# A change to a kernel

A Trainium2 kernel in raw Bass. Each change is traced through the code before it is run; then its result is given, and at the end why.

## The inputs

From the reference program:

~~~python
D_MODEL = 1024
BATCH = 1
SEQ = 512
DEPTH = 1
CTX_LEN = 256
GRID_W = 64
F_GROUPS = 4
F_GROUP_DIM = 128
F_DIM = F_GROUPS * F_GROUP_DIM
NQK_HEADS = 4
NV_HEADS = 8
DK = 128
DV = 128
QK_DIM = NQK_HEADS * DK
V_DIM = NV_HEADS * DV
QKV_DIM = 2 * QK_DIM + V_DIM
CONV_K = 3
CHUNK = 64
BETA_OFF = QKV_DIM
A_OFF = BETA_OFF + 2 * NV_HEADS
GDN_IN_COLS = A_OFF + 2 * NV_HEADS
Z_OFF = GDN_IN_COLS
F_OFF = Z_OFF + V_DIM
GA_OFF = F_OFF + F_DIM
GB_OFF = GA_OFF + D_MODEL
IN_COLS = GB_OFF + D_MODEL
N_EXPERTS = 32
TOP_K = 4
D_EXPERT = D_MODEL
SWIGLU_ALPHA = 1.702
SWIGLU_LIMIT = 7.0
MOE_BLOCK = 128
EPS = 1e-6
DEPTH_2 = 2
HEAD_DIM = 64
NA_HEADS = 4
SW_HEADS = 6
SW_KV_HEADS = 2
AX_HEADS = 6
AX_KV_HEADS = 2
MIX_WIDTH = (NA_HEADS + SW_HEADS + AX_HEADS) * HEAD_DIM
NA_WIN_ROWS = 8
NA_WIN_COLS = 16
SW_RADIUS = 128
BLOCK = 128
T5_BUCKETS = 32
T5_MAX_DIST = 128
ROPE_THETA = 10000.0
FFN_HIDDEN = ((8 * D_MODEL + 3 * 256 - 1) // (3 * 256)) * 256
IN_WIDTH = sum(IN_SPLITS)
def setup_inputs(seed=0):
    out = dict(first_inputs(seed))
    for name, value in second_inputs(seed + 1).items():
        if name != "x":
            out[name + "_2"] = value
    return out
def setup_inputs(seed=0):
    import zlib
    import numpy as np
    out = dict(_drawn_inputs(seed))
    spreads = {}
    factors = {'ctx': 8.0,
     'c_ctx': 8.0,
     'norm1_g': 3.558,
     'gdn_norm_g': 5.773,
     'b_router': 5.091,
     'b_gate': 8.0,
     'b_up': 8.0,
     'b_down': 8.0,
     'g_attn_2': 8.0,
     'rpb_na_2': 7.161,
     'sink_sw_2': 8.0,
     't5_table_2': 8.0,
     'gq_ax_2': 8.0,
     'gk_ax_2': 8.0,
     'g_group_2': 8.0,
     'g_ffn_2': 8.0,
     'g_final_2': 5.451}
    for name, (base, spread) in spreads.items():
        noise = np.random.default_rng([zlib.crc32(name.encode()), seed]).standard_normal(out[name].shape)
        drawn = base * np.exp(spread * noise) if base else spread * noise
        out[name] = __import__('jax').numpy.asarray(drawn.astype(out[name].dtype))
    for name, factor in factors.items():
        out[name] = (out[name] * factor).astype(out[name].dtype)
    return out
~~~

## The kernel

This version passes the check below. Parts that the changes do not touch are left out, as marked.

~~~python
from contextlib import ExitStack
import numpy as np
import concourse.bass as bass
from concourse import mybir
F32 = mybir.dt.float32
F32R = mybir.dt.float32r
I32 = mybir.dt.int32
U32 = mybir.dt.uint32
ACT = mybir.ActivationFunctionType
ALU = mybir.AluOpType
AX = mybir.AxisListType
P = 128
D = 1024
KD = D // P
SEQ = 512
NT = SEQ // P
CTX = 256
NC = CTX // P
GRID_W = 64
ROWS = SEQ // GRID_W
EPS = 1e-6
BANK = 512
NQK, NV, DH = 4, 8, 128
QKV = (2 * NQK + NV) * DH
BA_OFF, BA = QKV, 4 * NV
Z_OFF = QKV + BA
F_OFF = Z_OFF + NV * DH
NG = 4
GA_OFF = F_OFF + NG * P
GB_OFF = GA_OFF + D
NE, TOPK = 32, 4
# ... lines 32 to 37 left out
NA_H, SW_H, AX_H, KV_H = 4, 6, 6, 2
# ... lines 39 to 46 left out
        self.hi, self.lo = hi, lo
    def __getitem__(self, at):
        return Pair(self.hi[at], self.lo[at])
def pair(make, name, shape):
    return Pair(make(name + "_hi", shape, F32R), make(name + "_lo", shape, F32R))
def matmul3(nc, out, lhs, rhs, start, stop):
    nc.tensor.matmul(out, lhs.hi, rhs.hi, start=start, stop=False)
    nc.tensor.matmul(out, lhs.hi, rhs.lo, start=False, stop=False)
    return nc.tensor.matmul(out, lhs.lo, rhs.hi, start=False, stop=stop)
class Shared:
    pass
class Stage:
    def __init__(self, nc, name, sems, rings=(), pool_dma=()):
        self.nc, self.name, self.sems, self.rings, self.pool_dma = nc, name, sems, rings, pool_dma
    def __enter__(self):
        self.stack = ExitStack()
        self.handles = []
        def sem(label):
            h = self.nc.alloc_semaphore(f"{self.name}_{label}", num=FIRST_SEM + len(self.handles))
            self.handles.append(h)
            return h
        made = {label: sem(label) for label in self.sems}
        for ring, n in self.rings:
            made[ring] = [sem(f"{ring}{i}") for i in range(n)]
        for label, n in self.pool_dma:
            made[label] = [self.nc.alloc_semaphore(f"{self.name}_{label}{i}") for i in range(n)]
            if n == 1:
                made[label] = made[label][0]
        self.s = made
        return self
    def sb(self, name, shape, dtype=F32):
        return self.stack.enter_context(self.nc.sbuf_tensor(f"{self.name}_{name}", shape, dtype))
    def block(self):
        self.blk = self.stack.enter_context(ExitStack())
        return self.blk.enter_context(self.nc.Block())
    def __exit__(self, *exc):
        if exc[0] is not None:
            return False
        self.blk.close()
        self.nc.all_engine_barrier(sems_to_clear=range(FIRST_SEM, FIRST_SEM + len(self.handles)))
        for h in self.handles:
            self.nc.release_semaphore(h)
        self.stack.close()
        return False
def mod_stage(nc, g, I, C):
    R, RAW, RP = 2, 5, 3
    HK = KD // 2
    n = 2 * D // BANK
    w_mod, b_mod = I["w_mod"][0], I["b_mod"][0]
    with Stage(nc, "m1", ["small", "silu", "shi", "slo", "fold", "cols", "colsa", "colsb", "free", "done", "hi", "lo", "zero", "x"], [("w", RAW)], [("norms", 1)]) as st:
# ... lines 97 to 99 left out
        fold = st.sb("fold", [4, 1])
# ... lines 101 to 103 left out
        WP = pair(st.sb, "WP", [P, RP, HK, BANK])
# ... lines 105 to 109 left out
        def _(sp):
            def half(i):
# ... lines 112 to 176 left out
                    nc.vector.tensor_tensor(WP.lo[:, i % RP], W[:, i % RAW], WP.hi[:, i % RP].bitcast(F32), ALU.subtract).then_inc(s["lo"], 1)
# ... lines 178 to 211 left out
        self.sources, self.at, self.mod_at, self.mods = [], [], [], mods
# ... lines 213 to 264 left out
class ModUnits:
    sems = ["bred", "bout"]
    def __init__(self, nc, g, units):
# ... lines 268 to 270 left out
        steps = [2 if u in (2, 5) else 1 for _, u in units]
        self.before = [sum(steps[:i]) for i in range(len(steps) + 1)]
# ... lines 273 to 277 left out
        self.acc = st.sb("bacc", [P, 2, D]) if acc is None else acc
        self.na = self.acc.shape[1]
    def accumulate(self, dve, ring, stream, i):
# ... lines 281 to 285 left out
        acc = self.acc[:, q % self.na]
        if self.units[q][1] not in (2, 5):
            piece = piece.rearrange("p (m k) -> p k m", k=KD)
            acc = acc.rearrange("p (k m) -> p k m", k=KD)
# ... lines 290 to 339 left out
def norm_stage(nc, g, name, src, tiles, gain, shift, dst, rows_out=None, begin=None, load=None, known=False, ahead=None, then=None):
    T = tiles * P
    F = 4
    split = isinstance(dst, Pair)
    with Stage(nc, name, ["sq", "rt", "rs", "xn", "tr", "full", "hia", "hid", "lo", "st", "ah"]) as st:
        s = st.s
        junk = st.sb("junk", [P, D])
        ss = st.sb("ss", [P, tiles])
        rt = g.root if known else st.sb("rt", [P, tiles])
# ... lines 349 to 395 left out
                    nc.vector.tensor_tensor(dst.lo[:, k, :], full[:, k % F, 0:T], dst.hi[:, k, :].bitcast(F32), ALU.subtract).then_inc(s["lo"], 1)
# ... lines 397 to 408 left out
        def _(sp):
# ... lines 410 to 414 left out
            if rows_out is not None:
                rows = rows_out.rearrange("(t p) d -> p t d", p=P)
# ... lines 417 to 419 left out
                sp.wait_ge(s["st"], 16 * tiles)
# ... lines 421 to 427 left out
        self.bias = st.sb("nsb", [P, NT])
        self.half = st.sb("nsh", [P, NT])
# ... lines 430 to 452 left out
class TileNorm(TileRoots):
    sems = TileRoots.sems + ["nxn", "ntr", "nfa", "nfd", "nhi", "nlo"]
    HALF = KD // 2
# ... lines 456 to 502 left out
        for i, (at, part) in enumerate(((self.high(t), full[:, self.HALF:KD, :]), (self.low(t), full[:, 0:self.HALF, :]))):
# ... lines 504 to 563 left out
def linear_stage(nc, g, name, lhs, kc, tiles, nchunks, who, evac, stream, following=None, extra=None, after=None, residual=None, side=None,
# ... lines 565 to 570 left out
    with Stage(nc, name, ["piece", "mm", "hi", "done", "act", "dve", "ex", "after", "t", "sq", "ah"] + (mods.sems if mods else []) + side.sems + (norm.sems if norm else [])) as st:
        s = st.s
        own, pre = int(first is not None), stream.pre
        WP = pair(st.sb, "WP", [P, RP - own, 2, BANK])
# ... lines 575 to 597 left out
                eng.wait_ge(s["mm"], (c + 1) * tiles)
# ... lines 599 to 788 left out
class SumColumns(Side):
# ... lines 790 to 808 left out
    def act(self, act, p):
        if p == self.end:
            for n, t, k0 in self.parts():
                act.wait_ge(self.s["ytr"], n + 1)
                self.nc.scalar.copy(self.dst.hi[:, k0:k0 + 4, t * P:(t + 1) * P], self.bank(n)).then_inc(self.s["yhi"], 1)
    def dve(self, dve, p):
        if p == self.end:
            for n, t, k0 in self.parts():
                at = (slice(None), slice(k0, k0 + 4), slice(t * P, (t + 1) * P))
                dve.wait_ge(self.s["yhi"], n + 1)
# ... lines 819 to 825 stand in the diff
    T = CTX + SEQ
    HALF = T // 2
# ... lines 828 to 844 stand in the diff
            nonlocal at
            at += n
            return flat[0:rows, at - n:at]
        Wb = part(KD * BA).rearrange("p (k n) -> p k n", n=BA)
        al = part(H2)
        dt = part(H2)
        xa, ab, ex, ln, dif = [part(NCH * H2).rearrange("p (c n) -> p c n", n=H2) for _ in range(5)]
        ea = part(H2)
        rp = part(LAYERS * P, LL).rearrange("p (l n) -> p l n", n=P)
        tb = part(SW_H, 32)
# ... lines 855 to 875 stand in the diff
            sp.dma_start(al, I["a_log"][0].rearrange("(o a) h -> o (a h)", o=1).to_broadcast([P, H2])).then_inc(s["row"], 16)
            sp.dma_start(dt, I["dt_bias"][0].rearrange("(o a) h -> o (a h)", o=1).to_broadcast([P, H2])).then_inc(s["row"], 16)
            for c in range(R, NCH2):
                sp.wait_ge(s["lo"], (c - R + 1) * 2)
                sp.dma_start(W[:, c % R], wv[:, :, c * 2 * P:(c + 1) * 2 * P]).then_inc(s["w"][c % R], 16)
                if c == 2:
                    sp.dma_start(g.selrow[:, :, :], I["t_selrow"]).then_inc(s["sel"], 16)
        @blk.gpsimd
        def _(pool):
            nc.gpsimd.memset(rp, 0.0).then_inc(s["z"], 1)
            pool.dma_start(tb, I["t5_table_2"]).then_inc(s["rows"], 16)
            pool.dma_start(hot, I["t_t5hot"]).then_inc(s["rows"], 16)
# ... lines 888 to 891 left out
            pool.wait_ge(s["rows"], 16 * 5)
            pool.sem_inc(s["t5"], 1)
            for l in range(LAYERS):
                pool.dma_start(scratch.pad[l], rp[:, l, :]).then_inc(s["rows"], 16)
            pool.wait_ge(s["rows"], 16 * 7)
            pool.wait_ge(s["t5add"], 1)
            pool.dma_start(scratch.rb, rb).then_inc(s["rows"], 16)
            for l in range(LAYERS):
                pool.dma_start(scratch.padrep[l], scratch.pad[l].rearrange("(o r) n -> o (r n)", o=1).to_broadcast([GRID_W, LL * P])).then_inc(s["rows"], 16)
            pool.wait_ge(s["rows"], 16 * 10)
            pool.dma_start(scratch.rbrep, scratch.rb.rearrange("(o h) n -> o (h n)", o=1).to_broadcast([P, SW_H * RB])).then_inc(s["rows"], 16)
            pool.wait_ge(s["rows"], 16 * 11)
# ... lines 904 to 910 stand in the diff
            last.then_inc(s["tw"], 1)
            for m in range(NM):
                o = m % SL
                pe.wait_ge(s["lo"], m + 1)
# ... lines 915 to 941 stand in the diff
                    pe.wait_ge(s["v"], 6)
                    for d in range(2):
                        h = slice(d * NV, (d + 1) * NV)
                        nc.tensor.matmul(gcp[:, :, h], g.cum[:, d, :], g.lg[:, :, h], start=True, stop=True)
                    nc.tensor.matmul(gep, g.ones[:, :], g.lg[:, :, :], start=True, stop=True).then_inc(s["gmm"], 1)
                if m == 8:
                    pe.wait_ge(s["gc"], 1)
                    pe.wait_ge(s["a"], 7)
                    for c in range(4):
                        last = nc.tensor.transpose(g.PS[0:H2, 7, c * P:(c + 1) * P], g.cols[:, 1, c, :], g.ident[:, :])
                    last.then_inc(s["gtr"], 1)
                if m == 10:
                    pe.wait_ge(s["gt"], 1)
                    for c in range(4, NCH):
                        last = nc.tensor.transpose(g.PS[0:H2, 7, (c - 4) * P:(c - 3) * P], g.cols[:, 1, c, :], g.ident[:, :])
                    last.then_inc(s["gtr"], 1)
                if 3 <= m < 3 + NQ:
                    q = m - 3
# ... lines 960 to 969 stand in the diff
                    if n == 0:
# ... lines 971 to 987 stand in the diff
                c = m // 2
                if c < R:
                    act.wait_ge(g.early, 64)
                else:
                    act.wait_ge(s["w"][c % R], 16 * (c // R))
                if m >= RP:
                    act.wait_ge(s["mm"], m - RP + 1)
                nc.scalar.copy(WP.hi[:, m % RP], W[:, c % R, :, (m % 2) * P:(m % 2 + 1) * P]).then_inc(s["hi"], 1)
            split(0)
            split(1)
            act.wait_ge(s["zero"], 2)
            act.wait_ge(s["cw"], 1)
            for m in range(NM + 1):
                if m + 2 < NM:
                    split(m + 2)
                if m == 1:
                    act.wait_ge(s["bmm"], 1)
                    nc.scalar.copy(baT[:, CTX:T], bax).then_inc(s["bt"], 1)
                    nc.scalar.copy(baT[:, 0:CTX], bac).then_inc(s["bt"], 1)
                if m < NM:
                    o, b = m % SL, m % 2
                    bx, bc = g.PS[:, 2 * o, :], g.PS[:, 2 * o + 1, 0:CTX]
                    w = cw[:, 4 * NM + m:4 * NM + m + 1]
                    act.wait_ge(s["mm"], m + 1)
                    if m >= 2:
# ... lines 1013 to 1033 stand in the diff
                    act.wait_ge(s["a"], 2)
                    nc.scalar.activation(ln, ex, ACT.Ln, bias=g.onecol[:, 0:1]).then_inc(s["a"], 1)
                    nc.scalar.activation(ea, al, ACT.Exp).then_inc(s["a"], 1)
                if m == 7:
                    act.wait_ge(s["gc"], 1)
                    act.wait_ge(s["a"], 3)
                    nc.scalar.activation(ex, g.cols[:, 1], ACT.Exp).then_inc(s["a"], 1)
                    act.wait_ge(s["v"], 7)
                    nc.scalar.activation(g.cols[:, 3], dif, ACT.Exp).then_inc(s["a"], 1)
                    nc.scalar.activation(g.cols[:, 4], gep, ACT.Exp).then_inc(s["a"], 1)
# ... lines 1044 to 1052 stand in the diff
        @blk.vector
        def _(dve):
            def split(m):
                dve.wait_ge(s["hi"], m + 1)
                nc.vector.tensor_tensor(WP.lo[:, m % RP], W[:, (m // 2) % R, :, (m % 2) * P:(m % 2 + 1) * P], WP.hi[:, m % RP].bitcast(F32),
                                        ALU.subtract).then_inc(s["lo"], 1)
            def scale(n):
                dve.wait_ge(s["bc"], n + 1)
                nc.vector.tensor_tensor(scaled(n), scaled(n), g.PS[:, scale_bank(n), 0:HALF], ALU.mult).then_inc(s["nrm"], 1)
# ... lines 1062 to 1081 stand in the diff
                b = m % 2
                if m + 2 < NM:
                    split(m + 2)
# ... lines 1085 to 1091 stand in the diff
                    dve.wait_ge(s["a"], 4)
                    nc.vector.tensor_scalar(xa, xa, 0.0, None, ALU.max).then_inc(s["v"], 1)
                    dve.wait_ge(s["v"], 3)
                    nc.vector.tensor_tensor(xa, xa, ln, ALU.add).then_inc(s["v"], 1)
                    dve.wait_ge(s["v"], 4)
                    nc.vector.tensor_tensor(xa, xa, ea[:, None, :].to_broadcast([P, NCH, H2]), ALU.mult).then_inc(s["v"], 1)
                    dve.wait_ge(s["v"], 5)
                    nc.vector.tensor_scalar(g.lg[:, :, :], xa, -1.0, None, ALU.mult).then_inc(s["v"], 1)
                    dve.wait_ge(s["t5mm"], 1)
                    nc.vector.tensor_tensor(rb, g.PS[0:SW_H, 7, :], mk, ALU.add).then_inc(s["t5add"], 1)
                if m == 7:
                    dve.wait_ge(s["gmm"], 1)
                    nc.vector.tensor_copy(g.cols[:, 1], gcp).then_inc(s["gc"], 1)
                    dve.wait_ge(s["gc"], 1)
                    nc.vector.tensor_tensor(dif, gep, g.cols[:, 1], ALU.subtract).then_inc(s["v"], 1)
                if m == 9:
                    dve.wait_ge(s["a"], 5)
                    nc.vector.scalar_tensor_tensor(out=g.cols[:, 2], in0=ex, scalar=-1.0, in1=g.cols[:, 0], op0=ALU.mult, op1=ALU.mult)
                if m >= 12:
                    scale(2 * (m - 12))
                    scale(2 * (m - 12) + 1)
                dve.wait_ge(s["pad"], m + 1)
                ax = acc[:, b, CTX:].rearrange("p (r c) -> p r c", c=GRID_W)
# ... lines 1115 to 1121 stand in the diff
                    kind = "x" if out is ax else "c"
                    if kind in seen:
                        dve.wait_ge(s["tap"], seen[kind])
                    ins = nc.vector.scalar_tensor_tensor(out=out, in0=inp, scalar=w, in1=out, op0=ALU.mult, op1=ALU.add)
                    if q == len(mixed) - 1:
                        ins.then_inc(s["con"], 1)
                    else:
                        ins.then_inc(s["tap"], 1)
                        n += 1
                        seen[kind] = n
# ... lines 1132 to 1139 stand in the diff
def scan_stage(nc, g, qkvT, oacc, uT, kept, sums, ybuf):
    STEPS = [(i, NC - 1 - i) for i in range(NC)] + [(i, 2 * NC + NT - 1 - i) for i in range(NC, NC + NT)]
    NSTEP, TOP = len(STEPS), LEVELS - 1
    BT = [(b, b // 2, b % 2) for b in range(4)]
    PAIRS, W2, SIDE, HP = range(4), 2 * P, NV * P, P // 2
    B4 = [P, 4, P]
    with Stage(nc, "sc", ["ld", "ldq", "abs", "e", "er", "kk", "kq", "L", "A1", "A2", "qd", "bv", "p0", "xm", "x0", "lm",
                          "pP", "pm", "pX", "x", "pT", "tv", "ta", "tb", "ks", "r", "u", "us", "o", "oe", "kv", "S"], pool_dma=[("back", 2)]) as st:
        s = st.s
        T, B, Q, L1, X2, Pm = [st.sb(name, [P, 4, 4, P]) for name in ("T", "B", "Q", "L", "X", "Pm")]
# ... lines 1150 to 1186 left out
        def rows(n, d):
# ... lines 1188 to 1217 left out
        def _(pool):
            def part(n, lv):
                at = TOP * n + lv - 1
                for q in PAIRS:
                    if lv == 1:
                        pool.wait_ge(s["L"], 16 * n + 8 + 2 * q + 2)
                    if at >= 4:
                        pool.wait_ge(s["pP"], 4 * (at - 4) + q + 1)
                    nc.gpsimd.tensor_tensor(alike(Lm(n, lv, q), lv), straight(L(n), q, lv), alike(level_mask(lv), lv), ALU.mult).then_inc(s["lm"], 1)
# ... lines 1227 to 1485 left out
def by_token_stage(nc, g, qkvT, uT, kept, sums):
    with Stage(nc, "bt", ["tr", "act", "dve"]) as st:
        s = st.s
        blk = st.block()
        NCH = NC + NT
# ... lines 1491 to 1504 left out
        def _(pe):
            for n, (c, q) in enumerate(groups):
                if n >= 8:
                    pe.wait_ge(s["dve"] if n % 2 else s["act"], (n - 8) // 2 + 1)
                for j in range(4):
                    last = nc.tensor.transpose(g.PS[:, n % 8, j * P:(j + 1) * P], qkvT[:, NQK + 4 * q + j, c * P:(c + 1) * P], g.ident[:, :])
                last.then_inc(s["tr"], 1)
        @blk.scalar
        def _(act):
            for n in range(0, len(groups), 2):
                act.wait_ge(s["tr"], n + 1)
                nc.scalar.copy(place(n), g.PS[:, n % 8, :].rearrange("p (j n) -> p j n", n=P)).then_inc(s["act"], 1)
        @blk.vector
        def _(dve):
            for n in range(1, len(groups), 2):
                dve.wait_ge(s["tr"], n + 1)
# ... lines 1521 to 1527 stand in the diff
        CS = st.sb("CS", [P, 2 * P])
        CL = st.sb("CL", [P, 4, HALF_SEQ])
        half = st.sb("half", [P, NG, HALF_SEQ])
        sg = st.sb("sg", [P, NG, 2, HALF_SEQ])
        middle = st.sb("middle", [P, NG, P])
        sq = st.sb("sq", [P, 2, NV, DH])
# ... lines 1534 to 1539 stand in the diff
        SUM_COS, DIF_SIN, SUM_SIN, DIF_COS = range(4)
        FEAT = {SUM_COS: slice(0, P), DIF_COS: slice(0, P), SUM_SIN: slice(P, 2 * P), DIF_SIN: slice(P, 2 * P)}
        @blk.sync
        def _(sp):
            wv = w_in.rearrange("(p k) n -> p k n", k=KD)
            for gr in range(NG):
                sp.dma_start(W[:, gr], wv[:, :, F_OFF + gr * P:F_OFF + (gr + 1) * P]).then_inc(s["w"][gr], 16)
            sp.dma_start(CS[:, :], dft_feat).then_inc(s["cs"], 16)
            sp.dma_start(CL[:, :, :], dft_seq).then_inc(s["cl"], 16)
            following.begin(sp, g.ring)
            for dst, src in rows:
# ... lines 1551 to 1591 left out
        def _(act):
            def upper(gr):
                act.wait_ge(s["mm"], gr + 1)
                nc.scalar.copy(half[:, gr, :], g.PS[:, gr, HALF_SEQ:SEQ]).then_inc(s["half"], 1)
            def gather(gr):
                act.wait_ge(s["g"], gr + 1)
                nc.scalar.copy(G[:, gr], g.PS[:, 4 + gr, :].rearrange("p (a n) -> p a n", n=P)).then_inc(s["ga"], 1)
            def high(gr):
                act.wait_ge(s["o"], gr + 1)
                nc.scalar.copy(FT.hi[:, gr, :].rearrange("p (m e) -> p e m", e=2), g.PS[:, gr, :].rearrange("p (e m) -> p e m", e=2)).then_inc(s["oh"], 1)
            for gr in range(NG):
                act.wait_ge(s["w"][gr], 16)
                nc.scalar.copy(WP.hi[:, gr], W[:, gr]).then_inc(s["hi"], 1)
            for t in range(NT):
# ... lines 1606 to 1614 stand in the diff
            upper(2)
            gather(1)
            high(0)
            upper(3)
            gather(2)
# ... lines 1620 to 1624 left out
        def _(dve):
            def folds(gr):
                dve.wait_ge(s["half"], gr + 1)
                nc.vector.tensor_tensor(sg[:, gr, 0, :], g.PS[:, gr, 0:HALF_SEQ], half[:, gr, :], ALU.add).then_inc(s["sg"], 1)
                nc.vector.tensor_tensor(sg[:, gr, 1, :], g.PS[:, gr, 0:HALF_SEQ], half[:, gr, :], ALU.subtract).then_inc(s["sg"], 1)
# ... lines 1630 to 1635 left out
                nc.vector.tensor_copy(fold[:, gr, 1, 0:1], sg[:, gr, 1, QUARTER:QUARTER + 1]).then_inc(s["fold"], 1)
            def low(gr):
                dve.wait_ge(s["oh"], gr + 1)
                nc.vector.tensor_tensor(FT.lo[:, gr, :].rearrange("p (m e) -> p e m", e=2), g.PS[:, gr, :].rearrange("p (e m) -> p e m", e=2),
                                        FT.hi[:, gr, :].rearrange("p (m e) -> p e m", e=2).bitcast(F32), ALU.subtract)
            for gr in range(NG):
                dve.wait_ge(s["hi"], gr + 1)
                nc.vector.tensor_tensor(WP.lo[:, gr], W[:, gr], WP.hi[:, gr].bitcast(F32), ALU.subtract).then_inc(s["lo"], 1)
            dve.wait_ge(s["lo"], NG)
            nc.vector.memset(fold[:, :, SUM_SIN, 0:1], 0.0).then_inc(s["zero"], 1)
            nc.vector.memset(middle[:, :, :], 0.0).then_inc(s["zero"], 1)
# ... lines 1647 to 1652 stand in the diff
            dve.wait_ge(s["zero"], 2)
            for gr in range(NG):
                folds(gr)
                nc.vector.tensor_tensor(o[:, gr], o[:, gr], rc[:, gr, :, None].to_broadcast([P, NV, DH]), ALU.mult)
                if gr == 3:
                    low(0)
            for gr in range(1, NG):
                low(gr)
def first_half(nc, g, I, C, scratch):
    def into(stack):
        return lambda name, shape, dtype=F32: stack.enter_context(nc.sbuf_tensor(name, shape, dtype))
    def halves(v, off=0):
        return [v[:, :, off + h * BANK:off + (h + 1) * BANK] for h in range(2)]
    def copy_out(dst):
        def out(e, c, t, bank):
            at = dst[:, t, c * BANK:(c + 1) * BANK]
            return nc.scalar.copy(at, bank) if e == "act" else nc.vector.tensor_copy(at, bank)
        return out
    win = I["w_in"][0]
    wv = win.rearrange("(p k) n -> p k n", k=KD)
    oacc = g.x[:, :, :].rearrange("p t (h n) -> p t h n", n=DH)
    with ExitStack() as big:
# ... lines 1675 to 1680 stand in the diff
            g.cols = sb("cols", [P, 5, NC + NT, 2 * NV])
            g.lg = sb("lg", [P, NC + NT, 2 * NV])
            g.gcT = sb("gcT", [2 * NV, CTX + SEQ])
            g.selrow = sb("selrow", [2 * NV, 2 * NV, P])
            qkvT = sb("qkvT", [P, QKV // P, CTX + SEQ])
            with ExitStack() as m2:
                uTc = pair(into(m2), "uTc", [P, KD, CTX])
                W = into(m2)("qkv_W", [P, 2, KD, 2 * P])
                taps = into(m2)("qkv_taps", [72, 2, P])
# ... lines 1690 to 1700 left out
            g.S = sb("S", [P, 2 * NV, DH])
# ... lines 1702 to 1715 left out
        rows = [(gn[:, :], I["gdn_norm_g"].rearrange("o p -> p o"))] + \
# ... lines 1717 to 1724 left out
        with ExitStack() as m4:
            gb = into(m4)("gb", [P, NT, D])
            oT = pair(into(m4), "oT", [P, NV, SEQ])
            with ExitStack() as m5:
                ga = into(m5)("ga", [P, 2, BANK])
# ... lines 1730 to 1746 left out
def shape_tables():
    i = np.arange(P)
    ident = np.eye(P, dtype=np.float32)
# ... lines 1750 to 1761 left out
    selrow = np.zeros((2 * NV, 2 * NV, P), np.float32)
# ... lines 1763 to 1767 left out
    scale = 1.0 / np.sqrt(SEQ * P)
# ... lines 1769 to 1776 left out
    def sb(name, shape, dtype=F32):
        return ctx.enter_context(nc.sbuf_tensor(name, shape, dtype))
    g = Shared()
    g.PS = ctx.enter_context(nc.psum_tensor("PS", [P, 8, BANK], F32))
# ... lines 1781 to 1786 left out
    g.ident = sb("ident", [P, P])
    g.ones = sb("ones", [P, P])
    g.eps = sb("eps", [P, 1])
# ... lines 1790 to 1793 left out
    g.silu = sb("silu", [P, 3, KD])
    g.ss = sb("ss", [P, NT])
# ... lines 1796 to 1803 left out
        m.w, m.silu = w, g.silu[:, 2 * min(i, 1), :]
# ... lines 1805 to 1820 left out
def router_stage(nc, g, I, r, xrows, gain, shift):
    NS = NT * TOPK
    with Stage(nc, "rt", ["ldw", "ldc", "rs", "xn", "st", "tr", "ha", "hd", "mm", "lgT", "lt", "lg", "v8", "i8", "idf", "nv", "ex", "rc", "oh", "mask",
# ... lines 1824 to 1842 left out
        sm = st.sb("sm", [P, NT])
        rc = st.sb("rc", [P, NT])
        oh = r.oh
# ... lines 1846 to 1859 left out
        rows = xrows.rearrange("(t p) d -> p t d", p=P)
# ... lines 1861 to 1990 left out
def experts_stage(nc, g, I, r, xrows, ybuf, gain, shift):
    RAW, RP, STEP = 6, 4, 12
    with Stage(nc, "ex", ["tx", "xf", "xh", "xT", "gm", "um", "sg", "h", "act", "ta", "ah", "aT", "y", "yst", "icp", "step",
# ... lines 1994 to 1996 left out
        WP = pair(st.sb, "WP", [P, RP, 2, D])
# ... lines 1998 to 2003 left out
        sel = st.sb("sel", [P, 2, P], F32R)
        ga = st.sb("ga", [P, D])
        ub = st.sb("ub", [P, D])
        sg = st.sb("sg", [P, D])
# ... lines 2008 to 2020 left out
        def _(sp):
# ... lines 2022 to 2027 left out
            def bias(row, b, e):
# ... lines 2029 to 2201 left out
                nc.vector.tensor_tensor(WP.lo[:, c % RP], W[:, c % RAW], WP.hi[:, c % RP].bitcast(F32), ALU.subtract).then_inc(s["lo"][c % RP], 1)
# ... lines 2203 to 2261 left out
def combine_stage(nc, g, I, r, ybuf, gate, gain, shift, dst, begin, ahead):
    R, F, N, PK = 8, 4, NT * TOPK, TOPK // 2
    with Stage(nc, "cb", ["row", "ldb", "ldg", "wp", "wf", "wt", "wft", "dg", "acc", "sum", "m", "done", "sq1", "rt1", "rs1", "fin", "sq2", "rt2", "rs2",
# ... lines 2265 to 2273 left out
        acc = st.sb("acc", [P, 2, D])
        junk = st.sb("junk", [P, D])
        ss = st.sb("ss", [P, 2, NT])
        rt = st.sb("rt", [P, 2, NT])
# ... lines 2278 to 2400 left out
                nc.vector.tensor_tensor(dst.lo[:, k, :], full[:, k % F, :], dst.hi[:, k, :].bitcast(F32), ALU.subtract).then_inc(s["lo"], 1)
def moe(nc, g, I, scratch, right):
    def sb(name, shape, dtype=F32):
        return right.enter_context(nc.sbuf_tensor(name, shape, dtype, side="right"))
# ... lines 2405 to 2407 left out
    r.oh = sb("r_oh", [P, NT, TOPK, NE])
# ... lines 2409 to 2431 left out
        self.sq = st.sb("xsq", [P, 2, NH, HD])
        self.ss = st.sb("xss", [P, NT, NH])
        self.rt = st.sb("xrt", [P, NT, NH])
        self.rc = st.sb("xrc", [P, NT, NH])
        self.gg = st.sb("xgg", [P, 2, HD])
        self.cs = st.sb("xcs", [P, NT, 2, 2, HD // 4])
# ... lines 2438 to 2487 left out
def load_tables(nc, g, sp, rep_dram, sw_dram):
    L = 2 * NA_WIN_R - 1
# ... lines 2490 to 2522 left out
def attention_stage(nc, g, name, pj, qs, ks, vv, landed, mk, sk, small, gg, hT, following, first):
    N = HEADS * NT
# ... lines 2525 to 2527 left out
    cols = []
# ... lines 2529 to 2559 left out
    with Stage(nc, name, ["two", "ct", "ch", "cl", "vh", "vl", "vd", "neg", "mk", "mp", "ah",
# ... lines 2561 to 2568 left out
        nk, zero = small
# ... lines 2570 to 2575 left out
        def squares(j):
            return room.ysq[:, j % 2, :]
# ... lines 2578 to 2626 left out
                    nc.tensor.matmul(g.PS[:, 7, :], g.ones[:, :], rs, start=True, stop=True).then_inc(s["bc"], 1)
# ... lines 2628 to 2727 left out
        def _(dve):
# ... lines 2729 to 2733 left out
                    nc.vector.tensor_tensor(ks.lo[:, i, :], g.PS[:, c % 8, :], ks.hi[:, i, :].bitcast(F32), ALU.subtract).then_inc(s["cl"], 1)
# ... lines 2735 to 2740 left out
            for n in range(LAST):
                if n < N:
# ... lines 2743 to 2745 left out
                    if hh < NA_H:
                        i0 = NA_WIN_R - 2 - 2 * t
                        bias = g.natab[:, hh, i0:i0 + ROWS, :].rearrange("p i c -> p (i c)")
# ... lines 2749 to 2751 left out
                    elif is_sw(n):
                        o = (k0 - (t - 1)) * P
                        bias = g.swtab[:, hh - NA_H, o:o + w]
                        start = nk[:, hh - NA_H:hh - NA_H + 1]
                    else:
                        bias = zero[:, 0:1].to_broadcast([P, w])
# ... lines 2758 to 2801 left out
class LateGroup(Side):
# ... lines 2803 to 2806 left out
        self.cols = range(GROUPS[2][0], GROUPS[2][1])
    @staticmethod
    def room(pj):
        N, SLOT = HEADS * NT, SEQ + 4
        flat = pj[:, :, :].rearrange("p t n -> p (t n)")
        at = SW_OFF + 4 * SLOT
# ... lines 2813 to 2849 left out
    u, at = divmod(p, 7)
    return min(6 * KD, KD * u + min(KD, 2 * at + 2))
def ffn_up_stage(nc, g, name, hT, ha, stream, following, acc, first):
    RP = 3
    mods, ring = stream.mods, g.ring
    NB = 3 if mods else 4
    with Stage(nc, name, ["hi", "done", "gu", "sl", "ha", "hh", "hl"] + (mods.sems if mods else [])) as st:
        s = st.s
        pre, slot0 = stream.pre, first.view(stream.sources[0])
        WP = pair(st.sb, "WP", [P, RP - 1, KD, P])
# ... lines 2860 to 2928 left out
    st = Shared()
    rest = ModUnits(nc, g, [(g.mods[1], u) for u in (3, 4, 5)]) if l == 0 else None
    wi = columns(I["w_in_2"][l].rearrange("(p k) n -> p k n", k=KD), IN2)
    st.pj = Stream(linear_pieces([wi[c] for c in PJ_ORDER], KD), rest, evenly(3 * KD, 13))
    st.wo = Stream(linear_pieces(columns(I["w_o_2"][l].rearrange("(k p) n -> p k n", p=P), D), KD))
    st.fu = Stream(ffn_up_pieces(I["w_gu_2"][l]), ModUnits(nc, g, [(following, u) for u in range(6)]) if following else None, one_by_one)
    st.fd = Stream(linear_pieces(columns(I["w_down_2"][l].rearrange("(m p) n -> p m n", p=P), D), MF))
    return st
def layer(nc, g, I, l, scratch, streams, r, right, firsts, hT, out, first):
# ... lines 2938 to 2947 left out
    with ExitStack() as ctx:
        def sb(name, shape, stack=ctx):
            return stack.enter_context(nc.sbuf_tensor(named(name), shape, F32))
# ... lines 2951 to 2954 left out
        with ExitStack() as att:
            def part(name, shape, dtype):
                return att.enter_context(nc.sbuf_tensor(name, shape, dtype))
# ... lines 2958 to 2970 left out
            def extra(st):
                rows = I["b_mod_2"][l + 1:l + 2] if following else None
# ... lines 2973 to 3053 left out
    scratch.pad = [dram(f"s_pad{l}", (NA_H * (2 * NA_WIN_R - 1), P)) for l in range(LAYERS)]
# ... lines 3055 to 3079 left out
    I = {k[3:]: nc.dram_tensor(k, v.shape, _mybir.dt.from_np(v.dtype), kind="ExternalInput").ap() for k, v in arrays.items()}
# ... lines 3081 to 3084 left out
~~~

## The check

Each version is built for the chip and then run in the instruction-level simulator with its race detector on. The run must end, and the outputs must be finite and agree with the reference within bounds. A version can fail by a data race, a semaphore race, a deadlock, NaN or inf, wrong values, a read of memory that it has not written, or a refusal by the build. The simulator fills memory that was never written with NaN and refuses most reads of bytes that still belong to an earlier tile. The race detector takes semaphore waits and drains, with what follows from them, as order. Queue order serves between TensorE's matmuls and transposes, except in the row-tile case below; on another engine it does not order a compute instruction's write after an earlier compute instruction's read, whatever the distance. It also counts as data races, when nothing orders them, two engines on one PSUM bank and 32-partition quadrant, reads included; two matmuls from different row tiles of one tiling mode into one bank and quadrant; and two Pool instructions in which different Q7 cores both read or both write the same 16 partitions, the cores being counted from each operand's start partition. A wait on an engine's compute instruction covers its earlier compute instructions. Most reads of SBUF or PSUM bytes last written under another tensor's name are refused, padding included.

## Change 1, to the kernel above

~~~diff
--- before.py
+++ after.py
@@ -819,7 +819,7 @@
                 self.nc.vector.tensor_tensor(self.dst.lo[at], self.bank(n), self.dst.hi[at].bitcast(F32), ALU.subtract).then_inc(self.s["ylo"], 1)
 def qkv_stage(nc, g, I, uT, uTc, qkvT, scratch, W, taps):
     NM, R, RP, SL = QKV // P, 2, 3, 3
-    NQ = 2 * NQK
+    NQ, NR = 2 * NQK, 2 * NQK
     PW = GRID_W + 2
     NCH = NC + NT
     H2 = 2 * NV
@@ -828,17 +828,16 @@
     LL = NA_H * (2 * NA_WIN_R - 1)
     W2 = 2 * NA_WIN_C - 1
     with Stage(nc, "qkv", ["hi", "lo", "small", "tw", "cw", "zero", "mm", "pad", "tap", "con", "silu",
-                           "bw", "row", "sel", "bhi", "blo", "bmm", "bt", "ba", "v", "a", "gmm", "gc", "gtr", "gt", "z", "t5", "t5mm", "t5add",
-                           "sq", "sum", "rt", "rc", "bc", "nrm"], [("w", R)], [("rows", 1)]) as st:
+                           "bw", "row", "sel", "bhi", "blo", "bmm", "bt", "ba", "bs", "v", "a", "gmm", "gc", "gtr", "gt", "z", "t5", "t5mm", "t5add",
+                           "sq", "sum", "len", "rt", "rc", "bc", "nrm"], [("w", R)], [("rows", 1)]) as st:
         s = st.s
         WP = pair(st.sb, "WP", [P, RP, KD, P])
-        BP = pair(st.sb, "BP", [P, KD, BA])
+        BP = st.sb("BP", [P, KD, 2, BA], F32R)
         cw = st.sb("cw", [P, 144])
         pad = st.sb("pad", [P, 2, ROWS + 2, PW])
         padc = st.sb("padc", [P, 2, CTX + 2])
         acc = st.sb("acc", [P, 2, T])
-        pick = st.sb("pick", [P, 4 * NQ - 1])
-        lsc = st.sb("lsc", [2 * NQ, 2])
+        pick = st.sb("pick", [P, 2 * NR - 1])
         flat = g.x[:, :, :].rearrange("p t d -> p (t d)")
         at = 0
         def part(n, rows=P):
@@ -855,21 +854,26 @@
         hot = part(RB, 32)
         mk = part(RB, SW_H)
         rb = part(RB, SW_H)
-        baT = part(T, BA)
-        rt = part(HALF, 2 * NQ)
-        rc = st.sb("rc", [2 * NQ, HALF])
+        baT = part(T, 2 * BA)
+        bas = part(NCH * BA).rearrange("p (c n) -> p c n", n=BA)
+        rt = part(HALF, NR)
+        rc = st.sb("rc", [NR, HALF])
         wv = I["w_in"][0].rearrange("(p k) n -> p k n", k=KD)
         NCH2 = NM // 2
-        bax = g.PS[0:BA, 6, :]
-        bac = g.PS[0:BA, 7, 0:CTX]
-        ba = g.PS[:, 7, 0:NCH * BA].rearrange("p (c n) -> p c n", n=BA)
+        bax = g.PS[0:2 * BA, 6, :]
+        bac = g.PS[0:2 * BA, 7, 0:CTX]
+        ba = g.PS[:, 7, 0:NCH * 2 * BA].rearrange("p (c n) -> p c n", n=2 * BA)
         gcp = g.PS[:, 7, 0:NCH * H2].rearrange("p (c n) -> p c n", n=H2)
         gep = g.PS[:, 7, 256:256 + NCH * H2].rearrange("p (c n) -> p c n", n=H2)
         blk = st.block()
         def scaled(n):
-            return qkvT[:, n // 2, (n % 2) * HALF:(n % 2 + 1) * HALF]
+            return qkvT[:, NQK + n // 2, (n % 2) * HALF:(n % 2 + 1) * HALF]
         def scale_bank(n):
-            return 6 + n % 2 if n < 8 else (2, 3, 4, 5, 6, 7, 0, 1)[n - 8]
+            return 6 + n % 2
+        def squares(q):
+            return qkvT[:, 12 + q % 4, :]
+        def lengths(q):
+            return g.PS[:, 6, HALF:HALF + NT * NQK].rearrange("p (t h) -> p t h", h=NQK)[:, :, q:q + 1]
         @blk.sync
         def _(sp):
             sp.dma_start(Wb, wv[:, :, BA_OFF:BA_OFF + BA]).then_inc(s["bw"], 16)
@@ -904,7 +908,7 @@
         @blk.tensor
         def _(pe):
             def scales(n):
-                nc.tensor.matmul(g.PS[:, scale_bank(n), 0:HALF], g.selrow[:, n, :], rc[:, :], start=True, stop=True).then_inc(s["bc"], 1)
+                nc.tensor.matmul(g.PS[:, scale_bank(n), 0:HALF], g.selrow[0:NR, n, :], rc[:, :], start=True, stop=True).then_inc(s["bc"], 1)
             pe.wait_ge(g.early, 64)
             for j in range(2):
                 last = nc.tensor.transpose(g.PS[:, 7, 72 * j:72 * j + 72], taps[:, j, :], g.ident[0:72, 0:72])
@@ -915,27 +919,28 @@
                 if m >= SL:
                     pe.wait_ge(s["pad"], m - SL + 1)
                 for k in range(KD):
-                    matmul3(nc, g.PS[:, 2 * o, :], WP[:, m % RP, k, :], uT[:, k, :], k == 0, k == KD - 1)
-                for k in range(KD):
-                    last = matmul3(nc, g.PS[:, 2 * o + 1, 0:CTX], WP[:, m % RP, k, :], uTc[:, k, :], k == 0, k == KD - 1)
+                    last = matmul3(nc, g.PS[:, 2 * o, :], WP[:, m % RP, k, :], uT[:, k, :], k == 0, k == KD - 1)
+                if m >= NQK:
+                    for k in range(KD):
+                        last = matmul3(nc, g.PS[:, 2 * o + 1, 0:CTX], WP[:, m % RP, k, :], uTc[:, k, :], k == 0, k == KD - 1)
                 last.then_inc(s["mm"], 1)
                 if m == 0:
                     pe.wait_ge(s["blo"], 1)
                     pe.wait_ge(s["cw"], 1)
-                    for k in range(KD):
-                        matmul3(nc, bax, BP[:, k, :], uT[:, k, :], k == 0, k == KD - 1)
-                    for k in range(KD):
-                        last = matmul3(nc, bac, BP[:, k, :], uTc[:, k, :], k == 0, k == KD - 1)
+                    for out, rows in ((bax, uT), (bac, uTc)):
+                        for k in range(KD):
+                            both = BP[:, k, :, :].rearrange("p a n -> p (a n)")
+                            nc.tensor.matmul(out, both, rows.hi[:, k, :], start=k == 0, stop=False)
+                            last = nc.tensor.matmul(out, both, rows.lo[:, k, :], start=False, stop=k == KD - 1)
                     last.then_inc(s["bmm"], 1)
                 if m == 2:
                     pe.wait_ge(s["bt"], 2)
                     for c in range(NCH):
-                        last = nc.tensor.transpose(ba[:, c, :], baT[:, c * P:(c + 1) * P], g.ident[0:BA, 0:BA])
+                        last = nc.tensor.transpose(ba[:, c, :], baT[:, c * P:(c + 1) * P], g.ident[0:2 * BA, 0:2 * BA])
                     last.then_inc(s["ba"], 1)
                 if m == 4:
                     pe.wait_ge(s["t5"], 1)
-                    pe.wait_ge(s["v"], 1)
-                    pe.wait_ge(s["a"], 1)
+                    pe.wait_ge(s["bs"], 1)
                     nc.tensor.matmul(g.PS[0:SW_H, 7, :], tb, hot, start=True, stop=True).then_inc(s["t5mm"], 1)
                 if m == 6:
                     pe.wait_ge(s["t5add"], 1)
@@ -960,10 +965,14 @@
                     pe.wait_ge(s["sq"], q + 1)
                     if q == 0:
                         pe.wait_ge(s["bt"], 2)
-                    for j in range(2):
-                        r = 2 * q + j
-                        last = nc.tensor.matmul(g.PS[0:2 * NQ, 6, 0:HALF], pick[:, 2 * NQ - 1 - r:4 * NQ - 1 - r],
-                                                qkvT[:, 12 + q % 4, j * HALF:(j + 1) * HALF], start=r == 0, stop=r == 2 * NQ - 1)
+                    if q < NQK:
+                        for t in range(NT):
+                            last = nc.tensor.matmul(lengths(q)[:, t, :], squares(q)[:, CTX + t * P:CTX + (t + 1) * P], g.ones[:, 0:1], start=True, stop=True)
+                    else:
+                        for j in range(2):
+                            r = 2 * (q - NQK) + j
+                            last = nc.tensor.matmul(g.PS[0:NR, 6, 0:HALF], pick[:, NR - 1 - r:2 * NR - 1 - r],
+                                                    squares(q)[:, j * HALF:(j + 1) * HALF], start=r == 0, stop=r == NR - 1)
                     last.then_inc(s["sum"], 1)
                 if m >= 12:
                     n = 2 * (m - 12)
@@ -971,17 +980,11 @@
                         pe.wait_ge(s["rc"], 1)
                         pe.wait_ge(s["gt"], 2)
                         pe.wait_ge(s["sel"], 16)
+                        pe.wait_ge(s["len"], 1)
                     else:
                         pe.wait_ge(s["nrm"], n)
                     scales(n)
                     scales(n + 1)
-            pe.wait_ge(s["pad"], NM - 1)
-            for n in range(8, 2 * NQ):
-                if n == 12:
-                    pe.wait_ge(s["nrm"], 8)
-                if n == 14:
-                    pe.wait_ge(s["pad"], NM)
-                scales(n)
         @blk.scalar
         def _(act):
             def split(m):
@@ -1013,21 +1016,24 @@
                         act.wait_ge(s["con"], m - 1)
                         act.wait_ge(s["silu"], m - 1)
                     nc.scalar.copy(pad[:, b, 1:ROWS + 1, 1:GRID_W + 1], bx.rearrange("p (r c) -> p r c", c=GRID_W))
-                    nc.scalar.mul(acc[:, b, CTX:], bx, w)
-                    nc.scalar.copy(padc[:, b, 1:CTX + 1], bc)
-                    nc.scalar.mul(acc[:, b, 0:CTX], bc, w).then_inc(s["pad"], 1)
+                    last = nc.scalar.mul(acc[:, b, CTX:], bx, w)
+                    if m >= NQK:
+                        nc.scalar.copy(padc[:, b, 1:CTX + 1], bc)
+                        last = nc.scalar.mul(acc[:, b, 0:CTX], bc, w)
+                    last.then_inc(s["pad"], 1)
                 if m >= 1:
+                    q = m - 1
+                    at = slice(CTX if q < NQK else 0, T)
                     act.wait_ge(s["con"], m)
-                    nc.scalar.activation(qkvT[:, m - 1, :], acc[:, (m - 1) % 2, :], ACT.Silu).then_inc(s["silu"], 1)
+                    nc.scalar.activation(qkvT[:, q, at], acc[:, q % 2, at], ACT.Silu).then_inc(s["silu"], 1)
                     if m <= NQ:
-                        q = m - 1
                         act.wait_ge(s["silu"], m)
                         if q >= 4:
                             act.wait_ge(s["sum"], q - 3)
-                        nc.scalar.activation(qkvT[:, 12 + q % 4, :], qkvT[:, q, :], ACT.Square).then_inc(s["sq"], 1)
+                        nc.scalar.activation(squares(q)[:, at], qkvT[:, q, at], ACT.Square).then_inc(s["sq"], 1)
                 if m == 3:
-                    act.wait_ge(s["v"], 1)
-                    nc.scalar.activation(g.cols[:, 0], ba[:, :, 0:H2], ACT.Sigmoid).then_inc(s["a"], 1)
+                    act.wait_ge(s["bs"], 1)
+                    nc.scalar.activation(g.cols[:, 0], bas[:, :, 0:H2], ACT.Sigmoid).then_inc(s["a"], 1)
                     act.wait_ge(s["v"], 2)
                     act.wait_ge(s["row"], 32)
                     nc.scalar.activation(ex, ab, ACT.Exp, scale=-1.0).then_inc(s["a"], 1)
@@ -1044,9 +1050,12 @@
                 if m == 9:
                     act.wait_ge(s["gtr"], 1)
                     nc.scalar.copy(g.gcT[0:H2, 0:4 * P], g.PS[0:H2, 7, :]).then_inc(s["gt"], 1)
+                if m == 7:
+                    act.wait_ge(s["sum"], NQK)
+                    nc.scalar.copy(g.qlen[:, :, :], g.PS[:, 6, HALF:HALF + NT * NQK].rearrange("p (t h) -> p t h", h=NQK)).then_inc(s["len"], 1)
                 if m == 10:
                     act.wait_ge(s["sum"], NQ)
-                    nc.scalar.activation(rt, g.PS[0:2 * NQ, 6, 0:HALF], ACT.Sqrt, bias=lsc[:, 1:2], scale=lsc[:, 0:1]).then_inc(s["rt"], 1)
+                    nc.scalar.activation(rt, g.PS[0:NR, 6, 0:HALF], ACT.Sqrt, bias=g.eps[0:NR, 0:1]).then_inc(s["rt"], 1)
                 if m == 11:
                     act.wait_ge(s["gtr"], 2)
                     nc.scalar.copy(g.gcT[0:H2, 4 * P:T], g.PS[0:H2, 7, 0:CTX]).then_inc(s["gt"], 1)
@@ -1062,20 +1071,16 @@
             nc.vector.memset(pad[:, :, :, :], 0.0).then_inc(s["zero"], 1)
             nc.vector.memset(padc[:, :, :], 0.0).then_inc(s["zero"], 1)
             nc.vector.memset(pick[:, :], 0.0).then_inc(s["zero"], 1)
-            nc.vector.memset(lsc[:, 0:1], 1.0).then_inc(s["zero"], 1)
-            nc.vector.memset(lsc[:, 1:2], EPS).then_inc(s["zero"], 1)
-            dve.wait_ge(s["zero"], 5)
-            nc.vector.memset(pick[:, 2 * NQ - 1:2 * NQ], 1.0)
-            nc.vector.memset(lsc[0:NQ, 0:1], float(DH))
-            nc.vector.memset(lsc[0:NQ, 1:2], EPS * DH)
+            dve.wait_ge(s["zero"], 3)
+            nc.vector.memset(pick[:, NR - 1:NR], 1.0)
             dve.wait_ge(s["tw"], 1)
             nc.vector.tensor_copy(cw[:, :], g.PS[:, 7, 0:144]).then_inc(s["cw"], 1)
             split(0)
             split(1)
             dve.wait_ge(s["bw"], 16)
-            nc.vector.tensor_copy(BP.hi[:, :, :], Wb).then_inc(s["bhi"], 1)
+            nc.vector.tensor_copy(BP[:, :, 0, :], Wb).then_inc(s["bhi"], 1)
             dve.wait_ge(s["bhi"], 1)
-            nc.vector.tensor_tensor(BP.lo[:, :, :], Wb, BP.hi[:, :, :].bitcast(F32), ALU.subtract).then_inc(s["blo"], 1)
+            nc.vector.tensor_tensor(BP[:, :, 1, :], Wb, BP[:, :, 0, :].bitcast(F32), ALU.subtract).then_inc(s["blo"], 1)
             dve.wait_ge(s["cw"], 1)
             n = 0
             for m in range(NM):
@@ -1085,7 +1090,11 @@
                 if m == 3:
                     dve.wait_ge(s["ba"], 1)
                     dve.wait_ge(s["row"], 32)
-                    nc.vector.tensor_tensor(xa, ba[:, :, H2:2 * H2], dt[:, None, :].to_broadcast([P, NCH, H2]), ALU.add).then_inc(s["v"], 1)
+                    nc.vector.tensor_copy(bas, ba[:, :, 0:BA]).then_inc(s["bhi"], 1)
+                    dve.wait_ge(s["bhi"], 2)
+                    nc.vector.tensor_tensor(bas, bas, ba[:, :, BA:2 * BA], ALU.add).then_inc(s["bs"], 1)
+                    dve.wait_ge(s["bs"], 1)
+                    nc.vector.tensor_tensor(xa, bas[:, :, H2:2 * H2], dt[:, None, :].to_broadcast([P, NCH, H2]), ALU.add).then_inc(s["v"], 1)
                     dve.wait_ge(s["v"], 1)
                     nc.vector.scalar_tensor_tensor(out=ab, in0=xa, scalar=-1.0, in1=xa, op0=ALU.mult, op1=ALU.max).then_inc(s["v"], 1)
                 if m == 5:
@@ -1115,7 +1124,7 @@
                 ac = acc[:, b, 0:CTX]
                 steps = [(ax, pad[:, b, i:i + ROWS, j:j + GRID_W], 3 * i + j) for i in range(3) for j in range(3) if (i, j) != (1, 1)]
                 cstep = [(ac, padc[:, b, j:j + CTX], 3 + j) for j in (0, 2)]
-                mixed = [steps[0], cstep[0], steps[1], cstep[1]] + steps[2:]
+                mixed = [steps[0], cstep[0], steps[1], cstep[1]] + steps[2:] if m >= NQK else steps
                 seen = {}
                 for q, (out, inp, tap) in enumerate(mixed):
                     w = cw[:, tap * NM + m:tap * NM + m + 1]
@@ -1132,8 +1141,6 @@
                 if m == 10:
                     dve.wait_ge(s["rt"], 1)
                     nc.vector.reciprocal(rc[:, :], rt).then_inc(s["rc"], 1)
-            for n in range(8, 2 * NQ):
-                scale(n)
 CLEARS = 3
 def level_place(lv):
     return (lv - 1) // 3, 1 + 2 * ((lv - 1) % 3)
@@ -1521,7 +1528,7 @@
                 nc.vector.tensor_copy(place(n), g.PS[:, n % 8, :].rearrange("p (j n) -> p j n", n=P)).then_inc(s["dve"], 1)
 HALF_SEQ, QUARTER = SEQ // 2, SEQ // 4
 def fourier_stage(nc, g, w_in, dft_feat, dft_seq, uT, FT, following, o, rows):
-    with Stage(nc, "fft", ["cs", "cl", "rows", "hi", "lo", "mm", "half", "sg", "zero", "fold", "g", "ga", "o", "oh", "sq", "ss", "rt", "rc"], [("w", NG)]) as st:
+    with Stage(nc, "fft", ["cs", "cl", "rows", "hi", "lo", "mm", "half", "sg", "zero", "fold", "g", "ga", "o", "oh", "sq", "ss", "qe", "sm", "rt", "rc"], [("w", NG)]) as st:
         s = st.s
         W = st.sb("W", [P, NG, KD, P])
         WP = pair(st.sb, "WP", [P, NG, KD, P])
@@ -1534,6 +1541,7 @@
         ss = st.sb("ss", [P, NT, NV])
         rt = st.sb("rt", [P, NT, NV])
         rc = st.sb("rc", [P, NT, NV])
+        qe = st.sb("qe", [P, NT, NQK])
         flat = W[:, :, :, :].rearrange("p g k n -> p (g k n)")
         fold, G = [flat[:, n * NG * 4 * P:(n + 1) * NG * 4 * P].rearrange("p (g a n) -> p g a n", g=NG, a=4) for n in range(2)]
         blk = st.block()
@@ -1606,9 +1614,9 @@
                 if t >= 2:
                     act.wait_ge(s["ss"], t - 1)
                 nc.scalar.activation(sq[:, t % 2], o[:, t], ACT.Square).then_inc(s["sq"], 1)
-            act.wait_ge(s["ss"], NT)
+            act.wait_ge(s["sm"], 2)
             act.wait_ge(s["lo"], NG)
-            nc.scalar.activation(rt[:, :, :], ss[:, :, :], ACT.Sqrt, bias=g.eps[:, 0:1], scale=1.0 / DH).then_inc(s["rt"], 1)
+            nc.scalar.activation(rt[:, :, :], ss[:, :, :], ACT.Sqrt).then_inc(s["rt"], 1)
             upper(0)
             upper(1)
             gather(0)
@@ -1647,6 +1655,11 @@
             for t in range(NT):
                 dve.wait_ge(s["sq"], t + 1)
                 nc.vector.reduce_sum(ss[:, t, :], sq[:, t % 2], AX.X).then_inc(s["ss"], 1)
+            nc.vector.tensor_scalar(qe[:, :, :], g.qlen[:, :, :], EPS * DH, EPS * EPS * DH, ALU.mult, ALU.add).then_inc(s["qe"], 1)
+            dve.wait_ge(s["ss"], NT)
+            dve.wait_ge(s["qe"], 1)
+            for r in range(2):
+                nc.vector.scalar_tensor_tensor(out=ss[:, :, r::2], in0=ss[:, :, r::2], scalar=1.0 / DH, in1=qe[:, :, :], op0=ALU.mult, op1=ALU.add).then_inc(s["sm"], 1)
             dve.wait_ge(s["rt"], 1)
             nc.vector.reciprocal(rc[:, :, :], rt[:, :, :]).then_inc(s["rc"], 1)
             dve.wait_ge(s["rc"], 1)
@@ -1675,6 +1688,7 @@
         base = nc.sbuf_base
         uT = pair(into(big), "uT", [P, KD, SEQ])
         uT.base = base
+        g.qlen = into(big)("qlen", [P, NT, NQK])
         with ExitStack() as mid:
             sb = into(mid)
             g.cum = sb("cum", [P, 2, P])
~~~

### Trace

**1. Inventory, in diff order.**
- Constants: NR = 8. Semaphores bs and len are added.
- Tiles: BP becomes one F32R tile [P, KD, 2, 32]; pick has 15 columns; lsc is dropped.
- Parts of g.x: baT has 64 rows, bas is new with 192 columns, and rt/rc have 8 rows.
- Views: bax/bac/ba are doubled. scaled(n) starts at block NQK and scale_bank is 6 + n%2. squares(q) and lengths(q) are new, the latter in bank 6, columns 256 to 271.
- PE: selrow is cut to 8 rows; context matmuls run only for m >= 4; BP products are merged; the m == 4 wait becomes bs; q sums go to lengths; k sums go through pick; a len wait at m = 12 is added; the tail scales are removed.
- ACT: the context part is skipped for m < 4; sigmoid reads bas; a copy into g.qlen is added at m == 7; Sqrt uses eps.
- DVE: fewer memsets, BP writes, bas copy and add, mixed shortened, tail scales gone.
- Fourier: semaphores qe and sm, a tile qe, and a changed RMS epsilon. g.qlen is allocated in `big`.

**2. BP and bank 7.** DVE writes `BP[:, :, 0, :]` (bhi 1), waits for it, and writes half 1 (blo 1). PE waits blo 1. The stationary view has 64 contiguous columns, so the output rows are 0 to 63: rows 0-31 are hi·x and 32-63 are lo·x. ACT copies both into baT, and bt reaches 2. At m = 2 PE waits bt 2 and transposes 6 blocks of 64 columns, 384 columns in all, which fits in 512. Both operands are SBUF and the identity is 64 by 64.

**3. bas.** DVE at m = 3 copies the first 32 columns (bhi 2), waits, then adds columns 32:64. Each instruction has one PSUM input. bs reaches 1 after the last PSUM read of ba. ACT reads only bas after bs 1, so PE's m = 4 write to bank 7 needs only bs 1, which also covers the earlier copy on DVE. The removed waits on v 1 and a 1 protected readers that no longer touch bank 7. This closes.

**4. g.x space.** Parts visible at 4 bytes each: Wb 256, al and dt 32, five of 96 = 480, ea 16, rp 128·LAYERS, tb 32, the three RB parts, baT 768, bas 192, rt 256. With LAYERS = 2 and RB = 512 (the width of a bank, which rb's `g.PS[0:SW_H, 7, :]` implies) the sum is 3824 of 4096 columns. It fits.

**5. Skipped context for m < 4.** PE leaves bank 2o+1 alone. ACT's last instruction, the mul into `acc[:, b, CTX:]`, carries pad. DVE's `mixed` is then the eight x steps, and `n` counts only issued taps, so `seen` stays right: 7 taps and one con. Silu and Square use `at = slice(CTX, T)`, and lengths read columns CTX onward only. qkvT[:, 0:4, 0:CTX] stays unwritten here. by_token reads blocks from NQK on. The scan's reads of q lie in lines left out, so nothing is settled about them.

**6. Lengths as values.** For q = 0..3 and t = 0..3, `squares(q)[:, 128 tokens]` is stationary and `g.ones[:, 0:1]` is moving, giving [128, 1] at column 256 + 4t + q. Each has start and stop, so no accumulation is open. The later pick group clears bits in bank 6 but not data, as the Trainium skill's PSUM page says. The lengths survive it as values.

**7. Bank 6 between PE and ACT.** PE handles q = m − 3, so q = 3 is at m = 6 (sum 4) and q = 4 is at m = 7. ACT's new read is

`act.wait_ge(s["sum"], NQK)` then `nc.scalar.copy(g.qlen..., g.PS[:, 6, HALF:...])` with len 1.

That reads all 128 partitions of bank 6. PE at m = 7 issues `nc.tensor.matmul(g.PS[0:NR, 6, 0:HALF], ...)`, a write into bank 6, quadrant 0. Does anything put this write after the copy? PE's waits up to that point:
- lo 8: split(7), issued by ACT and DVE in their trips m = 5;
- pad 5: ACT trip 4;
- v 6 and t5add 1, from DVE trip 5; a 3 at most lies behind them, also ACT trip 5;
- sq 5: Square of q = 4, ACT trip 5.

None reaches ACT's trip 7. The only wait on len stands under `if m >= 12`, n == 0.

**8. The reverse order.** Could ACT's copy come after the q = 4 matmuls? ACT before its copy waits:
- mm 8, incremented by the last projection matmul of m = 7, which PE issues before the q = 4 pair;
- split(9): mm 7;
- con 7 and silu 7; for q = 6, sum 3;
- gc 1 and v 7: DVE's work behind gmm, which PE issued at m = 6; a 3, ACT's own, from its m == 3 block;
- sum 4, from q = 3.

DVE before v 7 and con 7 waits pad 7 and hi up to 10, which give nothing past mm 7 on PE. So sum 5 is implied nowhere.

**9. Extent.** PE's q = 5 at m = 8 adds lo 9, pad 6, gc 1, a 7 and sq 6. Is a 7 after the copy? The seventh increment is `g.cols[:, 4]`, in ACT's first m == 7 block, which stands before the m == 9 block and the new m == 7 block, so it precedes the len copy. q = 6 needs sq 7, also before the copy. Only q = 7 (sq 8, ACT trip 8) is behind it. The q = 4, 5 and 6 writes are all unordered with the read. The columns are disjoint (0:256 against 256:272), but the skill's PSUM page says disjoint columns of one bank and quadrant still collide, and the check counts that pair.

**10. Scales.** n runs 0..7 over m = 12..15, writing banks 6 and 7. PE waits rc 1, gt 2, sel 16, len 1; later pairs wait nrm n. scaled(n) covers the k blocks 4..7 with both halves. selrow[0:8, n] picks row n of rc, and r = 2(q−4)+j matches it. The DVE loop scales the same eight. This is consistent.

**11. Fourier.** The old factor was 1/sqrt(DH(len+EPS)); moving it into the norm gives EPS·DH·(len+EPS), which matches `EPS * DH, EPS * EPS * DH`. Slice `r::2` pairs heads 2j + r with q head j. ACT waits sm 2 before Sqrt. qe is waited before use. g.qlen lives in `big`, [t, h] per token. This closes.

**12. Weighing.** Values and hang-freedom look sound on the printed lines, the unseen q reads of the scan aside. The collision in steps 7 to 9 does not depend on hidden code: ACT's read of bank 6 for g.qlen and PE's pick matmuls for q = 4 to 6 share quadrant 0 with no semaphore chain either way. It comes inside the qkv stage, before the scan and fft. The forecast is a data race on that PSUM bank.

Verdict before the run: it fails with a data race (chance of passing: 7 in 100).

### Result

The version failed with a data race.

~~~text
PsumBankConflict: PSUM bank conflict (core 0): Activation READ(PS) and the earlier PE WRITE(PS) both use PSUM bank 6, partitions 0-31, and nothing orders them: the earlier instruction is PE instruction #478 and engine Activation is only synchronized with PE instructions through #476.
Prior Instruction I-1008 :  PE Matmult out=[dt.float32@PS_set+3072:[[4096, 8], [1, 384]]] in=[dt.float32@qkvT_set+9600:[[12288, 128], [1, 384]], dt.float32@qkv_pick_set+6:[[15, 128], [1, 8]]] start_tensor_calc=False stop_tensor_calc=False tile_size=(128, 32) tile_position=(0, 0)  update:S[qkv_sum]++1
Current Instruction I-1566 : ACT TensorCopy wait:S[qkv_sum]>=4 out=[dt.float32@qlen_set:[[16, 128], [1, 16]]] in=[dt.float32@PS_set+3456:[[4096, 128], [1, 16]]]  update:S[qkv_len]++1
~~~

## Trying a fix

Step 7 found this: the Activation copy into `g.qlen`, waiting only `S[qkv_sum]>=4`, meets PE instruction #478, the second pick matmul of q = 4, in bank 6. The offsets put the lengths at columns 384 to 399, not 256 to 271. PE must wait for `len` before q = 4.

~~~diff
--- before.py
+++ after.py
@@ -966,4 +966,6 @@
                     if q == 0:
                         pe.wait_ge(s["bt"], 2)
+                    if q == NQK:
+                        pe.wait_ge(s["len"], 1)
                     if q < NQK:
                         for t in range(NT):
~~~

The wait puts every pick matmul after the copy. The new risk is a cycle: before that copy ACT needs `mm` 8, `sum` 4, `con` 7, `silu` 8, `gc` 1 and `v` 7, all reachable without the q = 4 sums, since `mm` 8 precedes the wait on PE. No count changes. The remaining doubt is the left-out scan, which could read the query context that is no longer written. Chance of passing: 86 in 100.

The patched version passed the check.

The run confirms that the wait on PE orders all pick matmuls after the copy; the patched version was not run on a chip. It cures the fault. In the forecast, "`silu` 8" is false: at m == 7 ACT waits `silu` 7. "PE must wait for `len` before q = 4" is too strong: the copy could instead follow ACT's wait for `sum` NQ at m == 10, where the wait at m = 12 already orders the later writes to bank 6. The copy could also stand in ACT's trip m = 6, with the new wait kept. The patch gives up the overlap of the pick matmuls with ACT's trip 7 up to the copy; the m = 12 wait becomes redundant.

## Why change 1 failed

The rule goes by bank and 32-partition quadrant, so disjoint columns do not help. The check counts the pair, and the Trainium skill's PSUM page reports such collisions on trn2, with wrong read data and status 1004. A run on a chip can go wrong whenever the two overlap in time; none was made. The original kernel read these sums only after `act.wait_ge(s["sum"], NQ)`, when all were done.

The trace in hindsight. The forecast was right. Steps 7 and 8 decided it.

False details:
- Steps 1 and 6, "columns 256 to 271" and "column 256 + 4t + q": HALF is 384, so columns 384 to 399 and 384 + 4t + q.
- Step 4, "tb 32", "rt 256" and "3824": tb, from `part(SW_H, 32)`, has 32 rows and takes 6 columns; rt takes 384; the sum is 3926 of 4096 on the same LAYERS and RB.
- Step 1, "Parts of g.x: ... rt/rc": only rt is a part of g.x; rc is a tile of its own, from `st.sb("rc", [NR, HALF])`.
- Step 7, "a 3 at most lies behind them, also ACT trip 5": DVE waits `a` 4, which ACT raises in its m == 3 block.
- Step 9, "0:256 against 256:272": 0:384 against 384:400.

None changes the finding. Step 5 left the scan's q reads open in left-out lines. The patched version keeps that part, so the check found no fault there.

To carry over. When an access to a PSUM bank is added, check the order both ways against every other engine's access to that bank and 32-partition quadrant, reads included: each must be ordered before it or after it, even at disjoint columns.
